# A change to a kernel

A Trainium2 kernel in Tile. Each change is traced through the code before it is run; then its result is given, and at the end why.

## The inputs

From the reference program:

~~~python
D_MODEL = 1024
BATCH = 1
SEQ = 1024
DEPTH = 1
PLE_DIM = 256
HEAD_DIM = 64
FOX_HEADS = 8
SB_HEADS = 8
FOX_WIDTH = FOX_HEADS * HEAD_DIM
SB_WIDTH = SB_HEADS * HEAD_DIM
D_FF = 2816
Q_BLOCK = 128
EPS = 1e-6
FORGET_BIAS_INIT = 2.0
IN_SIZES = (FOX_WIDTH, FOX_WIDTH, FOX_WIDTH, FOX_HEADS, SB_WIDTH, SB_WIDTH, SB_WIDTH, D_MODEL, D_MODEL)
IN_WIDTH = 3 * FOX_WIDTH + FOX_HEADS + 3 * SB_WIDTH + 2 * D_MODEL
kernel_name = "hybrid_fox_stickbreak_macaron_ple"
_drawn_inputs = setup_inputs
def setup_inputs(seed: int = 0) -> dict:
    key = jax.random.key(seed)
    ks = jax.random.split(key, 24)
    def w(k, shape, fan_in):
        return jax.random.normal(k, shape, jnp.float32) * (fan_in ** -0.5)
    def gain(k, shape):
        return 1.0 + 0.05 * jax.random.normal(k, shape, jnp.float32)
    L = DEPTH
    return {
        "x": jax.random.normal(ks[0], (BATCH, SEQ, D_MODEL), jnp.float32),
        "p": jax.random.normal(ks[1], (DEPTH, BATCH, SEQ, PLE_DIM), jnp.float32),
        "ffn1_norm": gain(ks[2], (L, D_MODEL)),
        "ffn1_w_gate": w(ks[3], (L, D_MODEL, D_FF), D_MODEL),
        "ffn1_w_up": w(ks[4], (L, D_MODEL, D_FF), D_MODEL),
        "ffn1_w_down": w(ks[5], (L, D_FF, D_MODEL), D_FF),
        "mix_norm": gain(ks[6], (L, D_MODEL)),
        "w_in": w(ks[7], (L, D_MODEL, IN_WIDTH), D_MODEL),
        "forget_bias": FORGET_BIAS_INIT + 0.1 * jax.random.normal(ks[8], (L, FOX_HEADS), jnp.float32),
        "q_norm": gain(ks[9], (L, HEAD_DIM)),
        "k_norm": gain(ks[10], (L, HEAD_DIM)),
        "w_branch_fox": w(ks[11], (L, FOX_WIDTH, D_MODEL), FOX_WIDTH),
        "w_branch_sb": w(ks[12], (L, SB_WIDTH, D_MODEL), SB_WIDTH),
        "w_out": w(ks[13], (L, D_MODEL, D_MODEL), D_MODEL),
        "ffn2_norm": gain(ks[14], (L, D_MODEL)),
        "ffn2_w_gate": w(ks[15], (L, D_MODEL, D_FF), D_MODEL),
        "ffn2_w_up": w(ks[16], (L, D_MODEL, D_FF), D_MODEL),
        "ffn2_w_down": w(ks[17], (L, D_FF, D_MODEL), D_FF),
        "ple_norm": gain(ks[18], (L, D_MODEL)),
        "w_ple_gate": w(ks[19], (L, D_MODEL, D_MODEL), D_MODEL),
        "w_ple_proj": w(ks[20], (L, PLE_DIM, D_MODEL), PLE_DIM),
    }
def setup_inputs(seed=0):
    import zlib
    import numpy as np
    out = dict(_drawn_inputs(seed))
    spreads = {}
    factors = {'ffn1_norm': 2.688,
     'forget_bias': 33.536,
     'q_norm': 7.221,
     'k_norm': 7.121,
     'ffn2_norm': 3.37,
     'ple_norm': 56.208}
    for name, (base, spread) in spreads.items():
        noise = np.random.default_rng([zlib.crc32(name.encode()), seed]).standard_normal(out[name].shape)
        drawn = base * np.exp(spread * noise) if base else spread * noise
        out[name] = __import__('jax').numpy.asarray(drawn.astype(out[name].dtype))
    for name, factor in factors.items():
        out[name] = (out[name] * factor).astype(out[name].dtype)
    return out
~~~

## The kernel

This version passes the check below. Parts that the changes do not touch are left out, as marked.

~~~python
from contextlib import ExitStack
from itertools import chain as seq, islice
import types
import concourse.bass as bass
import concourse.tile as tile
from concourse import mybir
from concourse._compat import with_exitstack
from concourse.masks import make_identity
F32 = mybir.dt.float32
F32R = mybir.dt.float32r
BF16 = mybir.dt.bfloat16
AF = mybir.ActivationFunctionType
# ... lines 13 to 15 left out
P = 128
S = 1024
# ... lines 18 to 27 left out
BUFS = {"X": 2, "H": 4, "RAW": 2, "WH": 3, "WL": 3, "T": 6, "GF": 2, "RN": 2,
        "Q": 2, "KH": 2, "KL": 2, "Y": 2, "PT": 4}
# ... lines 30 to 37 left out
):
    nc = tc.nc
    cp = ctx.enter_context(tc.tile_pool(name="const", bufs=1))
    st = ctx.enter_context(tc.tile_pool(name="stats", bufs=4))
    sb = ctx.enter_context(tc.tile_pool(name="sb", bufs=2))
# ... lines 43 to 48 left out
    def slot(tag, shape, dt=F32):
        pad = -shape[-1] % 16
        t = sb.tile([*shape[:-1], shape[-1] + pad], dt, tag=tag, bufs=BUFS[tag], name=nm(tag))
        return t[:, :, :shape[-1]] if pad else t
    def stat(shape, tag, bufs=4):
# ... lines 54 to 67 left out
    def order(key, ins):
        prev = last.get(key)
# ... lines 70 to 90 left out
    def wload(pieces, nk, n, tags=("WH", "WL"), eng_lo=nc.gpsimd):
        return wsplit(wraw_load(pieces, nk, n), nk, n, tags, eng_lo)
    def wraw_load(pieces, nk, n, tag="RAW"):
        raw = slot(tag, [P, nk, n])
        c = 0
        for src in pieces:
            w = src.shape[-1]
            nc.sync.dma_start(raw[:, :, c:c + w], src)
            c += w
        return raw
    def wsplit(raw, nk, n, tags=("WH", "WL"), eng_lo=nc.gpsimd):
        hi = whigh(raw, nk, n, tags[0])
        return hi, wlow(raw, hi, nk, n, tags[1], eng_lo)
    def whigh(raw, nk, n, tag):
        hi = slot(tag, [P, nk, n], F32R)
        order("wh", nc.scalar.copy(hi[:], raw[:]))
        return hi
    def wlow(raw, hi, nk, n, tag, eng_lo=nc.gpsimd):
# ... lines 109 to 113 left out
        for part in parts:
            ins = eng_lo.tensor_sub(lo[part], raw[part], f(hi[part]))
# ... lines 116 to 139 left out
    def scratch():
        return {"t": [slot("PT", [P, 2, 512]) for _ in range(2)], "n": 0}
    def norm_begin(X, i, half, q, tags=("Q", "Q", "KH", "KH")):
# ... lines 143 to 180 left out
    def norm_high(N, k):
        if "B" not in N:
            N["B"] = [slot("H", [P, 2, 4, 512], F32R) for _ in range(2)]
        nc.scalar.copy(N["B"][k // 4][:, 0, k % 4, :], N["x"][:, k, :])
    def norm_low(N, k, eng=nc.vector):
        B = N["B"][k // 4]
        eng.tensor_sub(B[:, 1, k % 4, :], N["x"][:, k, :], f(B[:, 0, k % 4, :]))
    def rows_begin(X, gB):
        return {"rows": True, "x": X, "g": gB, "h": {}, "r": {}}
    def spread(gB):
        ones = slot("T", [1, P])
# ... lines 192 to 198 left out
    def busy(n):
        if not zero:
            zero.append(slot("T", [P, 512], BF16))
            nc.vector.memset(zero[0][:], 0.0)
            return
        ps = bank("av")
        for _ in range(n):
            pe(nc.tensor.matmul(ps[:], zero[0][:, 0:P], zero[0][:], start=True, stop=True))
# ... lines 207 to 224 left out
    def rows_high(N, t, new_bank):
        cs = slice(t * P, (t + 1) * P)
        N["v"] = N.get("v", {})
        N["v"][t] = [turn(N["h"][t], b, new_bank()) for b in range(2)]
        for b in range(2):
            nc.scalar.copy(N["B"][b][:, 0, :, cs], N["v"][t][b])
    def rows_low(N, t):
        cs = slice(t * P, (t + 1) * P)
        for b, v in enumerate(N["v"].pop(t)):
            nc.vector.tensor_sub(N["B"][b][:, 1, :, cs], v, f(N["B"][b][:, 0, :, cs]))
# ... lines 235 to 264 left out
    def up_begin(N, X, gi, F, i):
# ... lines 266 to 270 left out
        elif i == 5:
            F.load(1)
    def up_step(N, X, dst, F, i, t):
# ... lines 274 to 276 left out
        elif i == 4:
# ... lines 278 to 282 left out
        elif i == 5:
            if t == 0:
                norm_sum(N[0], bank("pt"))
            elif t == 2:
# ... lines 287 to 291 left out
        elif i == 6:
            finished(X, dst, 1, t)
            if t == 0:
                norm_mul(N[0], 7)
                N[0]["q"]["t"].append(slot("Y", [P, 2, 512]))
# ... lines 297 to 334 left out
    HOMES = {"12": ("T",) * 4, 3: "H", 5: "X", 6: "H", 7: ("T",) * 4, 4: "X"}
    UP_TAGS = {"raw": {0: ("GF", "RN"), 1: ("WH", "WH"), 2: ("RAW", "RAW"), 3: ("WH", "WH"), 4: ("KH", "KL")}, "sum": {1: "WH", 2: "KL", 3: "KL"}, "hl": ("WL", "WL", "WL", "KL") + ("PT",) * 4 + ("WL", "WL", "WL", "PT"), "B": HOMES}
# ... lines 337 to 346 left out
    def make_down(wdown, hid, chunks, scale, sum_tags):
        D_ = {}
        OP = {}
        A_ = {}
# ... lines 351 to 364 left out
        def wd_sums(c, m):
# ... lines 366 to 368 left out
            elif m == 2:
                D_[c, "t2"] = [slot(sum_tags[1], [P, 2, 512])[:, 0:j1 - j0, :] for j0, j1 in pairs(c)]
                wd_sub(D_[c, "t2"], D_[c, 1, 1], D_[c, "t1"])
            elif m == 3:
                wd_sub(D_[c, 0, 1], D_[c, 1, 1], D_[c, 0, 1])
            else:
                wd_sub(D_[c, 1, 0], D_[c, 1, 0], D_[c, "t2"])
        def load_hid(c, i, held=None):
            raw = A_[c, i] = []
            tags = (("GF", "RN"), ("KH", "KL"), ("Q", "Q"))[(7 * c + i) % 3]
            for (j0, j1), tag in zip(pairs(c), tags):
                if held is not None and j1 == chunks[c][1]:
                    j1 -= 1
                t = slot(tag, [P, 2, 512])[:, 0:j1 - j0, :]
                nc.sync.dma_start(t, hid[j0:j1, :, PR[i][0], :].rearrange("j p n -> p j n"))
                raw.append(t)
            if held is not None:
                raw.append(held)
        def operand(c, i, which, k, src):
            if (c, i) not in OP:
                OP[c, i] = slot("H", [P, 2, 4, 512], F32R), slot("H", [P, 2, 4, 512], F32R)
            o = OP[c, i][which]
            n = src.shape[1]
            split(o[:, 0, k:k + n, :], o[:, 1, k:k + n, :], src, nc.scalar, nc.vector)
            return k + n
        def prep(c, i):
            wt = D_[c, *((0, 0), (1, 0), ("t2",), ("t1",), (1, 1), (0, 1), (1, 0))[i]]
            for which, src in ((1, wt), (0, A_.pop((c, i), ()))):
                k = 0
                for s in src:
                    k = operand(c, i, which, k, s)
            if c + 1 < len(chunks):
                if i == 3:
                    wd_block(c + 1, 0, 0, ("WH", "WH"))
                    wd_block(c + 1, 1, 0, (("RAW", "RAW"), ("WL", "WL"))[(c + 1) % 2])
                elif i == 5:
                    wd_block(c + 1, 0, 1, ("T", "T"))
                    wd_block(c + 1, 1, 1, ("T", "T"))
        def product(c, i, X):
            g = 0 if i in (0, 2, 5, 6) else 1
            fresh = i in (0, 1, 3)
            if fresh:
                groups[g] = [bank(t) for t in (("sc", "sc", "sc", "av"), ("pt", "pf", "pt", "pf"))[g]]
            act, wt = OP.pop((c, i))
            nk = chunks[c][1] - chunks[c][0]
            half, d = PR[i][2]
            def matmuls(t):
                n = 0
                for a, b in ((0, 0), (0, 1), (1, 0)):
                    for k in range(nk):
                        pe(nc.tensor.matmul(groups[g][t][:], wt[:, b, k, t * P:(t + 1) * P], act[:, a, k, :], start=(fresh and n == 0), stop=(i in (6, 1, 4) and n == 3 * nk - 1), skip_group_check=True))
                        n += 1
            def evict(t):
                xs = X[half][:, d * 4 + t, :]
                if scale == 1.0:
                    nc.vector.tensor_add(xs, groups[g][t][:], xs)
                else:
                    nc.vector.scalar_tensor_tensor(xs, groups[g][t][:], scale, xs, ALU.mult, ALU.add)
            return matmuls, evict
        def sums(c, i):
# ... lines 429 to 438 stand in the diff
        B = {}
        W, hls, E = {}, {}, {}
        turns = {"hl": 0}
        def load(n):
            W[n] = {"r": [slot(t, [P, 4, 256]) for t in tags["raw"].get(n, (("WH", "WH"), ("KH", "KL"))[n % 2])]}
            for kh in range(2):
                nc.sync.dma_start(W[n]["r"][kh][:], src(n)[:, 4 * kh:4 * kh + 4, :])
        def part(n, m):
            r = W[n]["r"]
            one, two = slice(0, P), slice(P, 256)
            if m == 6 or m == 5 and "s" in W[n]:
                return W[n]["s"][:, m - 5]
            return {1: r[0][:, :, one], 5: r[0][:, :, two], 7: r[0][:, :, two], 2: r[1][:, :, one], 3: r[1][:, :, one], 4: r[1][:, :, two]}[m]
        def plain(f_, half, parts=(0, 1), out=True):
            if parts[0] == 0:
                bank_of["plain", f_] = bank(("pt", "pf")[f_])
            ps = bank_of["plain", f_]
            i = 12 * parts[0]
            for kh in parts:
                hl, rb = hls[0, ((1, 2), (5, 4))[f_][kh]], B[("12", 3)[kh]] if half else N[0]["B"][kh]
                for a, b in ((0, 0), (1, 0), (0, 1)):
                    for k in range(4):
                        pe(nc.tensor.matmul(ps[:], hl[:, a, k, :], right(rb, b, k), start=(i == 0), stop=(i == 23)))
                        i += 1
            if i == 24 and out:
                silu(f_, half)
        def silu(f_, half):
            if 0 not in E:
                E[0] = [slot(t, [P, 2, 512]) for t in ("GF", "RN")]
            nc.scalar.activation(E[0][f_][:, half, :], bank_of.pop(("plain", f_))[:], first_fn)
            if first_done is not None and half:
                first_done(0, f_, E[0][f_])
        def sums(n, eng=nc.gpsimd, split_=False):
            a21 = part(n, 5)
            W[n]["s"] = slot(tags["sum"].get(n, "RAW"), [P, 2, 4, P])
            eng.tensor_add(part(n, 5), a21, part(n, 4))
            eng.tensor_sub(part(n, 6), part(n, 5), part(n, 1))
            if not split_:
                third_sum(n, eng)
        def third_sum(n, eng):
            eng.tensor_sub(part(n, 7), part(n, 1), part(n, 7))
        def last_sum(n, eng=nc.gpsimd):
            eng.tensor_sub(part(n, 2), part(n, 2), part(n, 6))
        def prep(n, m, eng=nc.vector):
            if m == (2 if n == 3 else 1) and n > 2:
                sums(n, nc.vector if n == 3 else nc.gpsimd)
            k = turns["hl"]
            turns["hl"] += 1
            tag = tags["hl"][k] if k < len(tags["hl"]) else tags.get("cycle", ("WL", "WL", "WL", "Q", "Q", "PT"))[k % 6]
            hl = hls[n, m] = slot(tag, [P, 2, 4, P], F32R)
            split(hl[:, 0], hl[:, 1], part(n, m), nc.scalar, eng)
            if m == 2 and n > 2:
                last_sum(n)
            if m == 3:
                if n + 2 < nm_:
                    load(n + 2)
                elif over is not None:
                    over(n + 2 - nm_)
        bank_of = {}
        def product(n, m, cols=slice(0, 512)):
# ... lines 499 to 503 left out
            hl = hls[n, m]
# ... lines 505 to 507 left out
            for a, b in ((0, 0), (0, 1), (1, 0)):
                for k in range(4):
                    pe(nc.tensor.matmul(ps[:, cols], hl[:, a, k, :], right(B[m], b, k)[:, cols], start=(first and i == 0), stop=(final and i == 11), skip_group_check=True))
                    i += 1
            return ps
        def home(m):
            tag = tags["B"][m]
# ... lines 515 to 521 left out
        def rows():
            return "rows" in N[0]
        def cut(t, a, j):
            return t[:, a, :, j * P:(j + 1) * P] if rows() else t[:, a, j:j + 1, :]
        def pieces(m, a, j):
            t = B[m]
            if not isinstance(t, list):
                return [(slice(0, 4), cut(t, a, j))]
            if rows():
# ... lines 531 to 539 left out
        def w(j, i):
            if rows():
# ... lines 542 to 546 left out
        def diff(j):
            if not rows():
                return h0(j, 0)
            if ("t1", j // 2) not in C:
                C["t1", j // 2] = slot(("RN", "GF")[j // 2], [P, 2, 4, P])
            return C["t1", j // 2][:, j % 2]
        def combo_a(j):
            if j == 0:
                B[1], B[2] = N[0]["B"]
                B[3] = home(3)
                B["12"] = home("12")
            if rows():
                C["w", j] = slot(tags["w"][j], [P, 2, 4, P])
                for i in range(2):
                    C["turn"] = C.get("turn", 0) + 1
                    nc.scalar.copy(w(j, i), turn(N[1]["h"][j], i, bank(("pf", "av", "pf", "sc", "pt", "av", "pt", "sc")[C["turn"] - 1])))
            else:
                norm_mul(N[1], j)
                norm_mul(N[1], j + 4)
            high("12", j, w(j, 0))
            high(3, j, w(j, 1))
        def combo_b(j, eng=None):
            if eng is not None:
                low("12", j, w(j, 0), eng)
            else:
                low(3, j, w(j, 1))
        def combo_t(j):
            if j == 0:
                B[5] = home(5)
            d = diff(j)
            if rows():
                nc.vector.tensor_sub(d, w(j, 0), f(cut(B[1], 0, j)))
                nc.vector.tensor_sub(d, d, f(cut(B[1], 1, j)))
            else:
                nc.vector.tensor_sub(d, w(j, 0), d)
            high(5, j, d)
        def combo_l(j):
            low(5, j, diff(j))
        def combo_u(j):
            nc.vector.tensor_sub(w(j, 0), w(j, 1), w(j, 0))
            nc.vector.tensor_sub(w(j, 1), w(j, 1), diff(j))
            if j == 0:
                B[6] = home(6)
            high(6, j, w(j, 1))
        def combo_s(j, m):
            if m == 6:
                low(6, j, w(j, 1))
                return
            if j == 0:
                B[7] = home(7)
            high(7, j, w(j, 0))
            low(7, j, w(j, 0))
        def combo_d(j):
            if rows():
                nc.vector.tensor_sub(w(j, 0), f(cut(B[2], 0, j)), w(j, 1))
                nc.vector.tensor_add(w(j, 0), w(j, 0), f(cut(B[2], 1, j)))
            else:
                nc.vector.tensor_sub(w(j, 0), h0(j, 1), w(j, 1))
        def combo_e(j):
            if j == 0:
                B[4] = home(4)
            high(4, j, w(j, 0))
            low(4, j, w(j, 0))
        def begin(s):
            if s == 0:
                sums(2, nc.vector, True)
            elif s == 1:
                for q in range(4):
                    combo_s(q, 7)
            elif s == 2:
# ... lines 617 to 642 stand in the diff
            elif m == 6:
                nc.scalar.copy(e1[:, 1, :], ps[:])
            elif m == 7:
                nc.scalar.copy(e2[:, 1, :], ps[:])
                nc.vector.tensor_add(e2[:, 1, :], e2[:, 1, :], U.bank_of[n, "d"][:])
            elif m == 2:
                nc.vector.tensor_add(e1[:, 0, :], e1[:, 0, :], ps[:])
            elif m == 3:
                nc.vector.tensor_add(e1[:, 1, :], e1[:, 1, :], ps[:])
            if not up:
                if m == 7:
                    nc.scalar.activation(e2[:, 1, :], e2[:, 1, :], AF.Silu)
                elif m == 4:
                    nc.scalar.activation(e2[:, 0, :], ps[:], AF.Silu)
                elif m == 3:
                    nc.scalar.activation(e1[:], e1[:], AF.Silu)
                return
            g1, g2 = E[n - 1]
            if m == 7:
                nc.vector.tensor_mul(g2[:, 1, :], g2[:, 1, :], e2[:, 1, :])
            elif m == 4:
                nc.vector.tensor_mul(g2[:, 0, :], g2[:, 0, :], ps[:])
                nc.sync.dma_start(hid[j, :, 1:3, :], g2[:])
            elif m == 3:
                nc.vector.tensor_mul(g1[:], g1[:], e1[:])
                nc.sync.dma_start(hid[j, :, 0, :], g1[:, 0, :])
        def hidden_sums(n, tags):
            j = n // 2
            block_sums(hid[j], *E[n - 1], tags)
            del E[n], E[n - 1]
        down = make_down(wdown, hid, [(0, 4), (4, 7), (7, 11)], 0.5, ("Y", "PT"))
        manual[0] = True
        with tc.manual_schedule():
            U.evict = evict
            entry(U)
            for s, (n, m) in enumerate(seqn):
                evict(n, m, U.product(n, m))
                U.begin(s)
                if s + LA < len(seqn):
                    U.prep(*seqn[s + LA])
                if n % 2 and m == (4 if n == 1 else 3) and n < nm_ - 1:
                    hidden_sums(n, ("PT", "PT"))
                if s + LA < len(seqn):
                    if seqn[s + LA] == (nm_ - 2, 3):
                        down.wd_block(0, 0, 0, ("WH", "WH"))
                        down.load_hid(0, 0)
                if (n, m) == (nm_ - 1, 7):
                    down.wd_block(0, 1, 0, ("RAW", "RAW"))
                    down.load_hid(0, 1)
                    down.prep(0, 0)
                elif (n, m) == (nm_ - 1, 3):
                    down.wd_block(0, 0, 1, ("T", "T"))
                    down.wd_block(0, 1, 1, ("T", "T"))
            down.load_hid(0, 2)
            X = [slot("X", [P, KD, 512]) for _ in range(2)][::-1]
            def load_resid(half):
                for b in range(2):
                    load_res(X, resid, half, b)
# ... lines 701 to 703 left out
            for s, (c, i) in enumerate(steps):
# ... lines 705 to 711 left out
                if s == 0:
# ... lines 713 to 716 left out
                    hidden_sums(nm_ - 1, ("KH", "KL"))
# ... lines 718 to 733 left out
    def wload_nat(w, cols, tags=(("WH", "WL"), ("WH", "WL")), eng_lo=nc.gpsimd):
        n = sum(b - a for a, b in cols)
        return [wload([kp(w)[:, 4 * kh:4 * kh + 4, a:b] for a, b in cols], 4, n, tags[kh], eng_lo) for kh in range(2)]
    ALT = (("T", "GF"), ("T", "RN"))
# ... lines 738 to 740 left out
    NAT = (("WH", "WL"), ("WH", "WL"))
    def mix_nat(cols, tags):
        n = sum(b - a for a, b in cols)
# ... lines 744 to 788 left out
    def fox_qk_units(pair, cell, tags=NAT, sq_tag="PT", new_bank=fill_bank):
        add_load(cell, lambda: mix_nat([(FQ + pair * P, FQ + pair * P + P), (FK + pair * P, FK + pair * P + P)], tags))
        def unit(t):
            weights(cell)
            if t == 0:
                cell["n"] = [slot("RN", [P, 4, 2, 2, HD]) for _ in range(2)]
# ... lines 795 to 811 left out
    def new_stacks():
        return slot("Q", [P, S], F32R), slot("KH", [P, S], F32R), slot("KL", [P, S], F32R)
    def fill_stacks(stacks, ps, cs, gain=None):
        Q, KH, KL = stacks
        a, b = slice(0, HD), slice(HD, P)
        if gain is None:
            nc.scalar.copy(KH[:, cs], ps[:])
            nc.vector.tensor_sub(KL[:, cs], ps[:], f(KH[:, cs]))
        else:
            nc.scalar.activation(KH[:, cs], ps[:], AF.Copy, scale=gain[:])
            nc.vector.scalar_tensor_tensor(KL[:, cs], ps[:], gain[:], f(KH[:, cs]), ALU.mult, ALU.subtract)
        for dst, src in ((Q[a, cs], KH[a, cs]), (Q[b, cs], KL[a, cs]), (KH[a, cs], KH[b, cs]), (KL[a, cs], KL[b, cs])):
# ... lines 824 to 849 left out
    def g_units(m, new_bank=fill_bank, raw=False):
        cell = {}
        if raw:
            raw_gates.append(m)
        add_load(cell, lambda: wload([kp(win)[:, :, GFOX + m * P:GFOX + m * P + P]], KD, P))
        def unit(half):
            ps = new_bank()
            yield from feat_steps(ps, half, weights(cell))
            g = slot("PT", [P, 512])
            order("act", nc.scalar.copy(g[:], ps[:]) if raw else nc.scalar.activation(g[:], ps[:], AF.Sigmoid))
            nc.sync.dma_start(gd[m, :, half * 512:half * 512 + 512], g[:])
        return [(24 * 0.216, unit(0)), (24 * 0.216, unit(1))]
    def p_units(d, pT, new_bank):
        cell = {}
        add_load(cell, lambda: wload([kp(w_ple_proj[0])[:, :, d * 512:d * 512 + 512]], 2, 512))
        def fetch():
# ... lines 866 to 877 left out
        def unit(t):
# ... lines 879 to 887 left out
            if half == 0:
                cell["o"] = slot("PT", [P, 2, 512])
# ... lines 890 to 894 left out
        return [(0.0, fetch())] + [(0.0, operand(k)) for k in range(2)] + units if d == 0 else units
# ... lines 896 to 919 left out
    def forget_sums(run):
        to = slot("GF", [P, 2, P])
# ... lines 922 to 930 left out
        fs = slot("PT", [NH, 2, 512])
# ... lines 932 to 947 left out
    def scores(step, fill):
        step["pr"] = []
        Q, KH, KL = step["st"]["st"]
        fox = step["fox"]
        def row(i):
# ... lines 953 to 955 left out
            T = slot("T", [P, S])
            if fox:
# ... lines 958 to 960 left out
                nc.gpsimd.tensor_add(T[:, d0:n], fb[:, d0:n], mask_fox[:])
                nm_ = 0
            else:
                G = slot(("GF", "RN")[i % 2], [P, S])
            for a in range(na) if fox else range(na - 1, -1, -1):
                c0, c1 = a * w, (a + 1) * w
                ps = bank("sc")
                q = Q[:, i * P:(i + 1) * P]
                pe(nc.tensor.matmul(ps[:, :w], q, KH[:, c0:c1], start=True, stop=False))
                pe(nc.tensor.matmul(ps[:, :w], q, KL[:, c0:c1], start=False, stop=True))
                if fox:
                    for x0, x1, add in ((c0, min(c1, d0), fb), (max(c0, d0), c1, T)):
                        if x0 < x1:
                            nc.vector.tensor_tensor_reduce(T[:, x0:x1], add[:, x0:x1], ps[:, x0 - c0:x1 - c0], -1.0, m[:, nm_ - 1:nm_] if nm_ else 3e38, ALU.add, ALU.min, m[:, nm_:nm_ + 1])
                            nm_ += 1
                else:
                    nc.scalar.activation(G[:, c0:c1], ps[:, :w], AF.Sigmoid, scale=-(HD ** -0.5))
                    nc.scalar.activation(T[:, c0:c1], ps[:, :w], AF.Sigmoid, scale=HD ** -0.5)
            if fox:
                nc.scalar.activation(T[:, :n], T[:, :n], AF.Exp, bias=m[:, nm_ - 1:nm_], scale=-1.0, accum_out=l[:])
                nc.vector.reciprocal(l[:], l[:])
                nc.gpsimd.tensor_mul(T[:, :n], T[:, :n], l[:].broadcast_to([P, n]))
            else:
                nc.gpsimd.affine_select(T[:, d0:n], T[:, d0:n], [[-1, P]], ALU.is_ge, 0.0, base=-1, channel_multiplier=1)
                def part(kp, T=T, G=G, n=n, d0=d0):
# ... lines 986 to 999 left out
                    nc.gpsimd.tensor_mul(T[:, c0:c1], T[:, c0:c1], G[:, c0 + 1:c1 + 1])
                pend.extend((step["id"], -kp, lambda kp=kp, part=part: part(kp)) for kp in range(step["c"], -1, -1))
                pend.sort(key=lambda e: e[:2])
            step["pr"].append(T)
# ... lines 1004 to 1010 left out
    def apply(step, fill):
# ... lines 1012 to 1016 left out
        def transposes(kpair):
# ... lines 1018 to 1025 left out
            pt = slot("PT", [P, 2, 512], F32R)
# ... lines 1027 to 1069 left out
        Y = step["y"]
        hh = step["head"] % 2
        ys = Y["t"][hh * HD:(hh + 1) * HD, c * 256:(c + 1) * 256]
        nc.scalar.copy(ys, av[HD:P, :256])
        def add():
# ... lines 1075 to 1077 left out
            if hh == 1 and c % 2 and not step["last"]:
                cs = slice(c // 2 * 512, c // 2 * 512 + 512)
                hi = slot("PT", [P, 512], F32R)
                a = nc.scalar.copy(hi[:], Y["t"][:, cs])
                b = nc.vector.tensor_sub(Y["t"][:, cs].bitcast(F32R), Y["t"][:, cs], f(hi[:]))
# ... lines 1083 to 1085 left out
                nc.sync.dma_start(yd[Y["idx"], 0][:, cs], f(hi[:]))
                nc.sync.dma_start(yd[Y["idx"], 1][:, cs], Y["t"][:, cs])
# ... lines 1088 to 1090 left out
    NG = 6
    def mix_start():
        mx["v"], mx["qk"] = {}, {}
        mx["u1"] = v_units(FV + 256, NH, mx["v"], wide_bank)
        tags = (("T", "Y"), ("T", "Y"))
        mx["u2"] = fox_qk_units(FOX_PAIRS[0], mx["qk"], tags, "KH", wide_bank)
# ... lines 1097 to 1102 left out
        def load_qk(i):
            if i == 0:
                raws["qk"] = [wraw_load(pieces[2 + kh], 4, 256, ("KH", "KL")[kh]) for kh in range(2)]
        cycle = ("WL", "WL", "WL", "Q", "Q", "PT")
        hl = ["WL", "WL", "WL", "KL"] + ["PT"] * 4 + ["WL", "WL", "WL", "PT"]
        hl += [cycle[k % 6] for k in range(12, 7 * NG - 6)] + ["WL", "WH", "WH", "Q"]
        tags_g = {"raw": UP_TAGS["raw"], "sum": UP_TAGS["sum"], "hl": hl,
                  "B": {"12": "H", 3: "H", 5: "X", 6: ("T",) * 4, 7: ("T", "T", "Y", "Y"), 4: "X"}}
        F = make_up(N, lambda n: kp(win)[:, :, GFOX + n * 256:GFOX + n * 256 + 256], NG, tags_g, AF.Sigmoid, gate_out, load_qk)
        E = F.E
        def evict(n, m, ps):
            if m == 1:
                E[n] = [slot(t, [P, 2, 512]) for t in ("GF", "RN")]
            e1, e2 = E[n]
            if m == 1:
                nc.scalar.copy(e1[:, 0, :], ps[:])
            elif m == 6:
                nc.scalar.copy(e1[:, 1, :], ps[:])
            elif m == 7:
# ... lines 1122 to 1124 left out
            elif m == 2:
                nc.vector.tensor_add(e1[:, 0, :], e1[:, 0, :], ps[:])
            elif m == 3:
# ... lines 1128 to 1130 left out
            elif m == 4:
# ... lines 1132 to 1138 left out
        def end():
            up_first(N, F)
            seqn = up_order(NG)
            L = len(seqn)
            for s, (n, m) in enumerate(seqn):
                evict(n, m, F.product(n, m))
                F.begin(s)
                if s + 4 < L:
                    F.prep(*seqn[s + 4])
                if s == L - 16:
                    raws["v"] = [wraw_load(pieces[kh], 4, 256 + NH, "PT") for kh in range(2)]
                elif s == L - 5:
                    mx["v"]["w"] = [wsplit(raws["v"][kh], 4, 256 + NH, ("T", "WL")) for kh in range(2)]
                elif s == L - 2:
# ... lines 1153 to 1155 left out
            B0, B1 = N[0]["B"], (F.B["12"], F.B[3])
# ... lines 1157 to 1160 left out
    def attention():
# ... lines 1162 to 1186 left out
        wk = slot("KL", [P, 6, NT * NH])
# ... lines 1188 to 1193 left out
        uq2, g12 = fox_qk_units(fox_pairs[2], qk[2]), g_units(12, raw=True)
        uq3, vy = fox_qk_units(fox_pairs[3], qk[3]), v_units(SV, 0, vs0)
        g13, s8, s9 = g_units(13, raw=True), sst(8), sst(9)
# ... lines 1197 to 1218 left out
        def load_fb(h):
            if h < 8:
                head = fox_pairs[h // 2] * 2 + h % 2
                fbs[h]["t"] = slot("GF", [P, S])
# ... lines 1223 to 1226 left out
        for h in range(16):
            fox = h < 8
            if h % 2 == 0:
                idx = fox_pairs[h // 2] if fox else 4 + (h - 8) // 2
                ys[h // 2] = {"t": slot("Y", [P, S]), "idx": idx}
# ... lines 1232 to 1234 left out
            total = sum(u[0] for u in fill[h])
# ... lines 1236 to 1246 left out
            for c in range(4):
                load_y(*Y_AT.get((h, c), ()))
# ... lines 1249 to 1252 left out
                rows = scores(step, take)
                turns = apply(prev.pop(0), take) if len(prev) == 2 else iter(())
                next(rows)
                run(islice(turns, (1, 2, 1, 1)[c]))
                run(rows)
                run(turns)
                prev.append(step)
            take(True)
        rest = seq(*[g for _, g in fox_branch[5:]])
        for step in prev:
            run(apply(step, lambda: run(islice(rest, 6))))
        flush()
        run(rest)
        yt = ys[7]["t"]
        for half in range(2):
            cs = slice(half * 512, half * 512 + 512)
            split(yT[1][0][:, 3, cs], yT[1][1][:, 3, cs], yt[:, cs], nc.scalar, nc.vector)
    yT = []
    A = []
    Y_AT = {(13, 0): (0, 0, range(4)), (14, 2): (0, 1, range(4)), (15, 0): (1, 0, range(4, 6)), (15, 1): (1, 1, range(4, 6)), (15, 2): (1, 0, (6,)), (15, 3): (1, 1, (6,))}
    def load_y(g=None, b=None, ks=()):
        if g is None:
            return
        if len(yT) == g:
            yT.append([None, None])
        if yT[g][b] is None:
            yT[g][b] = slot("H" if g or b else "X", [P, 4, S], F32R)
        for k in ks:
            nc.sync.dma_start(f(yT[g][b][:, k % 4, :]), yd[k, b])
    def branch_steps(ps, g, m, half, w):
        i = 0
        for k in range(4):
            for a, b in ((0, 0), (0, 1), (1, 0)):
                pe(nc.tensor.matmul(ps[:], w[a][:, k, :], yT[g][b][:, k, half * 512:half * 512 + 512], start=(i == 0), stop=(i == 11)))
                i += 1
                yield 0.216
    def gated(dst, ps, gate, m, half):
        nc.sync.dma_start(dst, gd[gate * KD + m, :, half * 512:half * 512 + 512])
        nc.vector.tensor_mul(dst, dst, ps[:])
    def fox_branch_units():
        cells = [{} for _ in range(5)]
        for m in range(5):
            add_load(cells[m], lambda m=m: wload([kp(w_branch_fox[0])[:, :, m * P:(m + 1) * P]], 4, P))
        def unit(m, half):
            if half == 0:
                A.append(slot(("Q", "KH", "KL", "Y", "GF")[m], [P, S]))
            a = A[m]
            ps = bank("pf")
            yield from branch_steps(ps, 0, m, half, weights(cells[m]))
            gated(a[:, half * 512:half * 512 + 512], ps, 0, m, half)
        return [(12 * 0.216, unit(m, half)) for m in range(5) for half in range(2)]
    N = []
    xs = x[0].rearrange("(k p) n -> k p n", p=P)
    def first_entry(F):
        X = [slot("X", [P, 4, D]) for _ in range(2)]
        def load_x(t):
            nc.sync.dma_start(X[t // 4][:, t % 4, :], x_rows[0, t * P:(t + 1) * P, :])
        load_x(0)
        nc.scalar.activation(stat([P, 1], "ss")[:], mhalf[:, 0:1], AF.Silu)
        gB = slot("PT", [P, D])
        nc.scalar.dma_start(gB[0:1, :], ffn1_norm[0].unsqueeze(0))
        N.append(rows_begin(X[0], gB))
# ... lines 1315 to 1321 stand in the diff
        F.load(0)
        for t in range(4, NT):
            load_x(t)
        F.load(1)
        for i, gain in enumerate((mix_norm, ffn2_norm, ple_norm)):
            nc.sync.dma_start(gains[:, i, :], gain[0])
# ... lines 1328 to 1334 stand in the diff
        F.prep(0, 1)
        rows_high(N[0], 2, ps2)
        rows_low(N[0], 1)
        rows_high(N[0], 3, ps2)
        rows_low(N[0], 2)
        rows_stat(N[1], 0, "Y")
        rows_low(N[0], 3)
        F.prep(0, 2)
        rows_stat(N[1], 1, "Y")
        F.plain(0, 0, (0,))
        rows_mul(N[1], 0)
        rows_stat(N[1], 2, "PT")
        rows_mul(N[1], 1)
        F.prep(0, 5)
        rows_stat(N[1], 3, "PT")
        F.prep(0, 4)
        F.plain(0, 0, (1,), False)
        rows_mul(N[1], 2)
        F.a(0)
        F.b(0, nc.vector)
        F.b(0)
        rows_mul(N[1], 3)
        F.a(1)
        F.b(1, nc.vector)
        F.b(1)
        F.silu(0, 0)
        F.sums(1, nc.vector)
        F.load(2)
        for i in range(2):
            F.plain(1, 0, (i,))
            F.a(2 + i)
            F.b(2 + i, nc.vector)
            F.b(2 + i)
            F.prep(1, 1 + i)
        F.prep(1, 5)
        ps = F.product(1, 1)
        F.t(0)
        F.evict(1, 1, ps)
        F.t(1)
        F.l(0)
        ps = F.product(1, 2)
        F.t(2)
        F.prep(2, 1)
        F.l(1)
        F.t(3)
        F.l(2)
        F.evict(1, 2, ps)
        F.l(3)
        F.plain(0, 1)
        for fn in (F.u, lambda j: F.s(j, 6)):
            for j in range(2):
                fn(j)
        F.prep(2, 2)
        F.plain(1, 1)
        for fn in (F.u, lambda j: F.s(j, 6)):
# ... lines 1390 to 1396 stand in the diff
    nc.sync.dma_start(gqk[HD:P, :], k_norm[0].unsqueeze(1))
    nc.vector.tensor_scalar(gqk[0:HD, :], gqk[0:HD, :], HD ** -0.5, None, ALU.mult)
    attention()
    od = dp.tile([4, P, 7, 512], F32, name="branch_sums")
    xm = dp.tile([KD, P, S], F32, name="x_mix")
    xe = dp.tile([KD, P, S], F32, name="x_end")
    for m in range(5, KD):
        w = wload([kp(w_branch_fox[0])[:, :, m * P:(m + 1) * P]], 4, P)
        A.append(slot(("RN", "Q", "KH")[m - 5], [P, S]))
        for half in range(2):
            ps = bank(("sc", "sc", "sc", "pf", "pt", "pf")[2 * (m - 5) + half])
            run(branch_steps(ps, 0, m, half, w))
            gated(A[m][:, half * 512:half * 512 + 512], ps, 0, m, half)
    oproj = make_down(w_out[0].rearrange("(j k p) n -> k p j n", k=2, p=P), od, [(0, 4)], 1.0, ("WH", "PT"))
    Xm = [slot("X", [P, KD, 512]) for _ in range(2)][::-1]
    gs = {}
    def load_gate(m):
        gs[m] = slot(("T", "T", "T", "T", "KL", "Q", "T", "T")[m], [P, 2, 512])
        nc.sync.dma_start(gs[m][:], gd[KD + m].rearrange("p (h n) -> p h n", h=2))
        if KD + m in raw_gates:
            nc.scalar.activation(gs[m][:], gs[m][:], AF.Sigmoid)
    load_gate(0)
    w = wload([kp(w_branch_sb[0])[:, :, 0:P]], 4, P)
    for m in range(KD):
        nw = None
        if m + 1 < KD:
            load_gate(m + 1)
            nw = wload([kp(w_branch_sb[0])[:, :, (m + 1) * P:(m + 2) * P]], 4, P)
        if 1 < m < 6:
            load_res(Xm, xd, *((1, 1), (1, 0), (0, 0), (0, 1))[m - 2])
        if m == 4:
            oproj.wd_block(0, 0, 0, ("Y", "Y"))
        elif m == 6:
            oproj.prep(0, 0)
        elif m == 7:
            oproj.wd_block(0, 1, 0, ("RAW", "RAW"))
        g = gs[m]
        for half in range(2):
            ps = ps1()
            run(branch_steps(ps, 1, m, half, w))
            nc.vector.tensor_mul(g[:, half, :], g[:, half, :], ps[:])
            nc.vector.tensor_add(g[:, half, :], g[:, half, :], A[m][:, half * 512:half * 512 + 512])
            if m % 2 == 0 and half == 0:
                oproj.operand(0, 0, 0, m // 2, g[:, 0:1, :])
        if m % 2 and m < KD - 1:
            nc.sync.dma_start(od[m // 2, :, 1:3, :], g[:])
            block_sums(od[m // 2], gs[m - 1], g, ("PT", "PT"))
        w = nw
    N = []
    def second_entry(F):
        oproj.wd_block(0, 0, 1, ("T", "T"))
        oproj.load_hid(0, 1, gs[7][:, 0:1, :])
        nc.sync.dma_start(od[3, :, 2, :], gs[7][:, 1, :])
        oproj.prep(0, 1)
        oproj.wd_block(0, 1, 1, ("WL", "WL"))
        s12 = block_sums(od[3], gs[6], gs[7], ("PT", "PT"), nc.vector)
        oproj.load_hid(0, 2, s12[:, 1:2, :])
        for i in range(7):
# ... lines 1455 to 1460 left out
                for t in range(4):
                    matmuls(t)
                oproj.wd_sums(0, 1)
                oproj.wd_sums(0, 2)
                oproj.prep(0, 2)
                for t in range(4):
                    evict(t)
                continue
            up_begin(N, Xm, 1, F, i)
            for t in range(4):
                matmuls(t)
                evict(t)
                if t == 1 and 1 < i < 6:
                    oproj.sums(0, i + 1)
                up_step(N, Xm, xm, F, i, t)
        up_first(N, F)
    def ple_start():
        N, Xs, T = [], [], {}
        tags_p = {"raw": UP_TAGS["raw"], "sum": UP_TAGS["sum"], "hl": UP_TAGS["hl"], "cycle": ("WL", "WL", "WL", "PT", "PT", "PT"),
                  "B": {"12": "H", 3: "H", 5: "X", 6: ("T",) * 4, 7: "H", 4: "X"}}
        def fetch(n, i, tag, x=False):
            t = T[(n, i, "x") if x else (n, i)] = slot(tag, [P, 2, 512])
            nc.sync.dma_start(t[:], (xe if x else pd)[2 * n + i].rearrange("p (h n) -> p h n", h=2))
        def finish(n, i, h=slice(0, 2), cols=slice(0, 512), add_in_dma=True):
            e = E[n][i][:, h, cols]
            nc.vector.tensor_mul(e, e, T[n, i][:, h, cols])
            if add_in_dma:
                nc.gpsimd.dma_start(e, xe[2 * n + i].rearrange("p (h n) -> p h n", h=2)[:, h, cols], accum_op=ALU.add)
            else:
                nc.vector.tensor_add(e, e, T[n, i, "x"][:, h, cols])
                store(n, i, h, cols)
        def store(n, i, h=slice(0, 2), cols=slice(0, 512)):
            nc.sync.dma_start(out[0, (2 * n + i) * P:(2 * n + i + 1) * P, :].rearrange("p (h n) -> p h n", h=2)[:, h, cols], E[n][i][:, h, cols])
        F = make_up(N, lambda n: kp(w_ple_gate[0])[:, :, n * 256:n * 256 + 256], 4, tags_p, AF.Sigmoid)
        E = F.E
        h0, h1 = slice(0, 1), slice(1, 2)
        def evict(n, m, ps):
            if m == 1:
                E[n] = [slot(t, [P, 2, 512]) for t in ({2: ("Y", "Y"), 3: ("KH", "KH")}.get(n, ("GF", "RN")))]
            e1, e2 = E[n]
            if m == 1:
                nc.scalar.copy(e1[:, 0, :], ps[:])
            elif m == 6:
                nc.scalar.copy(e1[:, 1, :], ps[:])
            elif m == 7:
                nc.scalar.copy(e2[:, 1, :], ps[:])
                nc.vector.tensor_add(e2[:, 1, :], e2[:, 1, :], F.bank_of[n, "d"][:])
                nc.scalar.activation(e2[:, 1, :], e2[:, 1, :], AF.Sigmoid)
            elif m == 2:
                nc.vector.tensor_add(e1[:, 0, :], e1[:, 0, :], ps[:])
                if n == 3:
                    nc.scalar.activation(e1[:, 0, :], e1[:, 0, :], AF.Sigmoid)
            elif m == 3:
                nc.vector.tensor_add(e1[:, 1, :], e1[:, 1, :], ps[:])
                hs = h1 if n == 3 else slice(0, 2)
                nc.scalar.activation(e1[:, hs], e1[:, hs], AF.Sigmoid)
            elif m == 4:
                nc.scalar.activation(e2[:, 0, :], ps[:], AF.Sigmoid)
# ... lines 1519 to 1525 stand in the diff
            if not Xs:
                Xs.extend(X)
            up_begin(N, X, 2, F, i)
        def end():
            fetch(0, 0, "T")
            fetch(0, 1, "T")
            up_first(N, F)
            seqn = up_order(4)
            for s, (n, m) in enumerate(seqn[:-1]):
                evict(n, m, F.product(n, m))
                F.begin(s)
                if s + 4 < len(seqn):
                    F.prep(*seqn[s + 4])
                for fn, *args in AT.get(s, ()):
                    fn(*args)
            for cols in (slice(0, 256), slice(256, 512)):
                ps = F.product(3, 4, cols)
                nc.scalar.activation(E[3][1][:, 0, cols], ps[:, cols], AF.Sigmoid)
                finish(3, 1, h0, cols, False)
        return types.SimpleNamespace(begin=begin, step=lambda i, t: up_step(N, Xs, xe, F, i, t), end=end)
    ffn(N, ffn2_w_gate, ffn2_w_up, ffn2_w_down, xm, ad[1], UP_TAGS, second_entry, ple_start())
_INS = ["x", "x_rows", "p", "ffn1_norm", "ffn1_w_gate", "ffn1_w_up", "ffn1_w_down", "mix_norm", "w_in",
        "forget_bias", "q_norm", "k_norm", "w_branch_fox", "w_branch_sb", "w_out", "ffn2_norm",
        "ffn2_w_gate", "ffn2_w_up", "ffn2_w_down", "ple_norm", "w_ple_gate", "w_ple_proj"]
_OUTS = [((1, 1024, 1024), "float32")]
def kernel(**inputs):
    import numpy as _np
    import concourse.bacc as _bacc
    import concourse.tile as _tile
    from concourse import mybir as _mybir
    from concourse.bass_utils import run_bass_kernel_spmd as _run
    nc = _bacc.Bacc("TRN2", target_bir_lowering=False, num_devices=1, dynamic_dma_scratch_size=1024)
    arrays, args = {}, []
    for name in _INS:
        a = inputs[name.split("_rows")[0]]
        if name in ("x", "p"):
            a = _np.swapaxes(a, -1, -2)
        elif name in ("mix_norm", "ffn2_norm", "ple_norm"):
            a = _np.swapaxes(_np.reshape(a, (1, KD, P)), 1, 2)
        a = _np.ascontiguousarray(a)
        arrays[f"in_{name}_dram"] = a
        args.append(nc.dram_tensor(f"in_{name}_dram", a.shape, _mybir.dt.from_np(a.dtype), kind="ExternalInput").ap())
    for i, (shape, dtype) in enumerate(_OUTS):
        dt = _mybir.dt.from_np(_np.dtype(dtype))
        args.append(nc.dram_tensor(f"out_{i}_dram", shape, dt, kind="ExternalOutput").ap())
    with _tile.TileContext(nc) as tc:
        tile_hybrid_decoder_layer(tc, *args)
    r = _run(nc, [arrays], core_ids=[0])
    got = tuple(r.results[0][f"out_{i}_dram"] for i in range(len(_OUTS)))
    return _np.ascontiguousarray(_np.swapaxes(got[0], 1, 2))
~~~

## The check

Each version is built for the chip and then run in the instruction-level simulator with its race detector on. The run must end, and the outputs must be finite and agree with the reference within bounds. A version can fail by a data race, a semaphore race, a deadlock, NaN or inf, wrong values, a read of memory that it has not written, or a refusal by the build. The simulator fills memory that was never written with NaN and refuses most reads of bytes that still belong to an earlier tile. Tile gives a tile its slot at its first write; tiles of one tag take their slots in the order in which the code first writes them, while other ready work may be reordered; a deadlock over slots is found when the kernel is built. The race detector takes semaphore waits and drains, with what follows from them, as order. Queue order serves between TensorE's matmuls and transposes, except in the row-tile case below; on another engine it does not order a compute instruction's write after an earlier compute instruction's read, whatever the distance. It also counts as data races, when nothing orders them, two engines on one PSUM bank and 32-partition quadrant, reads included; two matmuls from different row tiles of one tiling mode into one bank and quadrant; and two Pool instructions in which different Q7 cores both read or both write the same 16 partitions, the cores being counted from each operand's start partition. A wait on an engine's compute instruction covers its earlier compute instructions. Most reads of SBUF or PSUM bytes last written under another tensor's name are refused, padding included.

## Change 1, to the kernel above

~~~diff
--- before.py
+++ after.py
@@ -429,10 +429,12 @@
             if c and i < 2 or i in (3, 4):
                 wd_sums(c, (1, 2, None, 3, 4)[i])
         return types.SimpleNamespace(sums=sums, wd_block=wd_block, wd_sums=wd_sums, load_hid=load_hid, operand=operand, prep=prep, product=product, chunks=chunks)
-    def up_order(nm_):
+    def up_order(nm_, rows=False):
         seqn = [(2, 1), (1, 5), (2, 2), (1, 6), (2, 6), (1, 7), (2, 5), (1, 3), (2, 7), (1, 4)]
+        if rows:
+            seqn.insert(-1, (3, 1))
         for n in range(3, nm_ - 1):
-            seqn += [(n, 1), (n - 1, 4), (n, 2), (n - 1, 3), (n, 6), (n, 5), (n, 7)]
+            seqn += [(n, 1)][rows and n == 3:] + [(n - 1, 4), (n, 2), (n - 1, 3), (n, 6), (n, 5), (n, 7)]
         n = nm_ - 1
         return seqn + [(n, 1), (n - 1, 4), (n, 2), (n, 6), (n, 5), (n, 7), (n - 1, 3), (n, 3), (n, 4)]
     def make_up(N, src, nm_, tags, first_fn, first_done=None, over=None):
@@ -617,26 +619,28 @@
                 last_sum(1, nc.vector)
             elif s == 3:
                 third_sum(2, nc.vector)
-            elif s == 7:
+            elif s == (10 if rows() else 7):
                 last_sum(2, nc.vector)
+            d_at, e_at = ((3, 4, 5, 6), (6, 7, 8, 9)) if rows() else ((2, 2, 5, 5), (5, 6, 7, 8))
             for j in range(4):
-                if s == (j + 2 if rows() else 2 + j // 2):
+                if s == d_at[j]:
                     combo_d(j)
-            if 3 < s < 8:
-                combo_e(s - 4)
+            for j in range(4):
+                if s == e_at[j]:
+                    combo_e(j)
         return types.SimpleNamespace(a=combo_a, b=combo_b, t=combo_t, l=combo_l, u=combo_u, s=combo_s, load=load, prep=prep, sums=sums, last_sum=last_sum, plain=plain, silu=silu, product=product, begin=begin, E=E, B=B, bank_of=bank_of)
     def ffn(N, wg, wu, wd, resid, hid, tags, entry, tail):
         wsrc = [kp(w[0]) for w in (wg, wu)]
         wdown = wd[0].rearrange("(j k p) n -> k p j n", k=2, p=P)
         LA = 4
         nm_ = 2 * NF
-        seqn = up_order(nm_)
+        seqn = up_order(nm_, "w" in tags)
         U = make_up(N, lambda n: wsrc[n % 2][:, :, n // 2 * 256:n // 2 * 256 + 256], nm_, tags, AF.Silu)
         E = U.E
         def evict(n, m, ps):
             up, j = n % 2, n // 2
             if m == 1:
-                E[n] = [slot(t, [P, 2, 512]) for t in (("GF", "RN"), ("Y", "Y"))[up]]
+                E[n] = [slot(t, [P, 2, 512]) for t in tags.get("E", {}).get(n, (("GF", "RN"), ("Y", "Y"))[up])]
             e1, e2 = E[n]
             if m == 1:
                 nc.scalar.copy(e1[:, 0, :], ps[:])
@@ -1315,7 +1319,7 @@
         N.append(rows_begin(X[1], gB))
         N[0]["B"] = [slot("H", [P, 2, 4, 512], F32R) for _ in range(2)]
         busy(0)
-        busy(6)
+        busy(8)
         spread(N[0]["g"])
         for t in range(1, 4):
             load_x(t)
@@ -1328,7 +1332,7 @@
         for t in range(4):
             rows_stat(N[0], t, ("PT", "WL", "WL", "PT")[t], True)
             rows_mul(N[0], t)
-        busy(4)
+        busy(10)
         rows_high(N[0], 0, ps1)
         rows_high(N[0], 1, ps1)
         rows_low(N[0], 0)
@@ -1390,7 +1394,7 @@
             for j in range(2, 4):
                 fn(j)
         F.prep(1, 6)
-    tags = {"raw": {1: ("KH", "KL")}, "sum": {}, "w": ("Q", "Q", "KH", "KL"), "hl": ("WL", "WL", "WL", "WH") + ("PT",) * 4 + ("WL", "WL", "WL", "PT"), "B": {"12": "X", 3: ("T",) * 4, 5: "H", 6: "H", 7: "X", 4: "X"}}
+    tags = {"raw": {1: ("KH", "KL")}, "sum": {}, "w": ("Q", "Q", "KH", "KL"), "E": {3: ("T", "T")}, "hl": ("WL", "WL", "WL", "WH") + ("PT",) * 4 + ("WL", "WL", "WL", "PT"), "B": {"12": "X", 3: ("T",) * 4, 5: "H", 6: "H", 7: "X", 4: "X"}}
     ffn(N, ffn1_w_gate, ffn1_w_up, ffn1_w_down, xs, ad[0], tags, first_entry, mix_start())
     gqk = cp.tile([P, 1], F32, name="gqk")
     nc.sync.dma_start(gqk[0:HD, :], q_norm[0].unsqueeze(1))
@@ -1519,7 +1523,7 @@
         F.evict = evict
         late = (slice(0, 512), False)
         AT = {6: [(fetch, 1, 0, "Q"), (fetch, 1, 1, "WH")], 7: [(finish, 0, 0)], 8: [(finish, 0, 1), (fetch, 3, 0, "Q", True), (fetch, 2, 1, "T")],
-              9: [(fetch, 3, 0, "T")], 10: [(finish, 1, 0)], 11: [(finish, 1, 1), (fetch, 3, 1, "Q"), (store, 0, 0)], 12: [(store, 0, 1), (fetch, 3, 1, "GF", True)],
+              9: [(fetch, 3, 0, "T"), (fetch, 3, 1, "KL", True)], 10: [(finish, 1, 0)], 11: [(finish, 1, 1), (fetch, 3, 1, "Q"), (store, 0, 0)], 12: [(store, 0, 1)],
               13: [(finish, 2, 1), (fetch, 2, 0, "RAW"), (fetch, 2, 0, "RAW", True)], 14: [(finish, 3, 0, h0, *late), (store, 1, 0)], 15: [(store, 1, 1)],
               16: [(finish, 3, 1, h1, *late)], 17: [(store, 2, 1), (finish, 2, 0, slice(0, 2), *late), (finish, 3, 0, h1, *late)]}
         def begin(i, X):
~~~

### Trace

1. The hunks in order.
- `up_order` takes `rows`. With it, (3,1) is inserted before the last of the ten base entries and dropped from the n=3 block.
- `begin`: for rows, `last_sum(2, ...)` moves from s=7 to s=10, `combo_d` from s=2..5 to 3..6, and `combo_e` from s=4..7 to 6..9. The non-rows values are 2,2,5,5 and 5,6,7,8, so `combo_e` moves one step later there too.
- `ffn` passes `"w" in tags`, and E[n] may take its tags from `tags["E"]`.
- `busy(6)` becomes `busy(8)` and `busy(4)` becomes `busy(10)`: TensorE matmuls into bank "av".
- `tags` gains E[3] = ("T","T").
- In `ple_start`, the fetch (3,1,"x") moves from s=12 on "GF" to s=9 on "KL".

2. The new order for ffn1. `[(n, 1)][rows and n == 3:]` slices with True or False, which is legal. Positions: 0 (2,1), 1 (1,5), 2 (2,2), 3 (1,6), 4 (2,6), 5 (1,7), 6 (2,5), 7 (1,3), 8 (2,7), 9 (3,1), 10 (1,4), 11 (2,4), 12 (3,2), 13 (2,3), 14 (3,6). Only positions 9 and 10 have swapped. For other n, and for rows=False, nothing is dropped. No product is lost or doubled.

3. Does B[4] exist before (1,4)? The product (1,4) is at s=10, and `combo_e(3)` runs in `begin(9)`. Each `combo_e(j)` follows `combo_d(j)`: 3→6, 4→7, 5→8, 6→9. `combo_d` overwrites w(j,0) after `combo_s(q, 7)` at s=1 has read it. In the non-rows form, d is (2,2,5,5) and e is (5,6,7,8), while the product (1,4) is at s=9, so B[4] is complete. That closes the value order.

4. Moving `combo_e` lengthens the life of `C["w", j]`. Its tags are `"w": ("Q", "Q", "KH", "KL")`, so w(0) and w(1) fill both slots of "Q", since BUFS gives Q 2. Does anything else ask for "Q" while they live? `prep` takes `tags["hl"][k]`, then the cycle `("WL", "WL", "WL", "Q", "Q", "PT")` at k % 6. The "hl" of ffn1 has 4+4+4 = 12 entries, so k=12, 13, 14 are WL, k=15 and 16 are Q, and k=17 is PT.

5. The value of k at s=0. The entry's preps are (0,1), (0,2), (0,5), (0,4), (1,1), (1,2), (1,5), (2,1), (2,2), (1,6): ten, k=0..9. The loop preps `seqn[s + 4]` with k = 10+s. So k=15 falls at s=5, for (3,1), and k=16 at s=6, for (1,4).

6. Before the change, at s=5: `combo_e(0)` had run at s=4, ending w(0), so one Q slot was free. At s=6, `combo_e(1)` had run at s=5. The two requests fitted exactly.

7. After the change, at s=5: `begin(5)` runs only `combo_d(2)`. Then prep(3,1) executes `split(hl[:, 0], hl[:, 1], part(n, m), nc.scalar, eng)` into a new "Q" tile. Both Q slots still hold w(0) and w(1). The release of w(0) must follow `high(4, j, w(j, 0))` and `low(4, j, w(j, 0))` of `combo_e(0)`, written in `begin(6)`, after this prep.

8. Can `combo_e(0)` get past the blocked prep? The code is inside `with tc.manual_schedule():`, whose name says that the written order is kept. The body of `high` is left out, but the later operations share ScalarE and VectorE with the prep: its high copy is on ScalarE, and its low subtraction is on VectorE and needs that copy. The Trainium skill's page on PSUM gives both queues as strict FIFO. With ScalarE waiting at the copy and VectorE at the subtraction, whichever of the two runs `combo_e(0)`'s reads cannot reach them. The copy waits for the release, and the release waits for instructions behind the copy: a cycle over the Q slots. The k=16 request at s=6 meets the same thing with w(1), ended only at s=7.

9. `last_sum(2)` at s=10. It does `eng.tensor_sub(part(n, 2), part(n, 2), part(n, 6))`, and parts 2 and 3 are the same bytes, `r[1][:, :, one]`. The operand of (2,3) is therefore the subtracted value. For n=1 the sum is at s=2 and prep(1,3) at s=3. For n=2, prep(2,3) is at s=13−4=9, so the split now reads the block before the subtraction at s=10. Before, the subtraction was at s=7. Had the run got this far, product 3 of n=2 would use the plain block, putting finite wrong sums into 128 gate columns over half the tokens. This fault is certain in value, but comes later than step 7.

10. T slots. B[3] takes four of six. `zero` and the `ones` of `spread` are early tiles, ended before E[3] is written. E[3] then fits, and it ends with `hidden_sums(3)`, long before the `wd_block` loads on "T". A T tile of [P, S] has the 4096 bytes of [P, 2, 512]. This closes by count.

11. PSUM chains. Evictions of m=1, 6, 7 and 4 show a running bank per n, so n=1, 2 and 3 are open together at s=9. The tag choice is in lines 499 to 503, left out. The "sc" group shows three concurrent banks, but no verdict rests on this.

12. `busy`: more repeats of `start=True, stop=True` matmuls into one "av" bank by the same engine. They read the zeroed tile written by memset in `busy(0)`. The values are unused, so this closes.

13. `ple_start`: the residual for (3,1) goes to "KL" at s=9. It is read by `finish(3, 1, h0, cols, False)` and `finish(3, 1, h1, ...)` through `T[n, i, "x"]`, both after s=9. The name and shape are the same. KL has two slots, and the raw tiles of n=3 and n=1 use it earlier. The sources of all KL tiles there are not all printed, so this stays unranked.

14. Weighing: the slot cycle at s=5 of ffn1 comes first and stops the build; step 9's wrong operand lies behind it. If the builder were free to move `combo_e(0)` ahead, wrong values would follow instead. The forecast is a deadlock over the Q slots found when the kernel is built.

Verdict before the run: it deadlocks (chance of passing: 4 in 100).

### Result

The version deadlocked.

~~~text
DeadlockException: Deadlock detected!
Tile KL_105_644 (needed by I-646, InstDMACopy from kernel.py::447) is waiting for a slot of tag 'KL' of pool 'sb' (bufs=2); all of that tag's slots are held by KL_15_139, KL_75_407.
Tile Q_107_682 (needed by I-683, InstTensorCopy from kernel.py::86) is waiting for a slot of tag 'Q' of pool 'sb' (bufs=2); all of that tag's slots are held by Q_59_309, Q_62_329.
If the tiles on a line above must be live at the same time, raise bufs= for their tag or give some of them another tag.
  line 1575, in kernel: with _tile.TileContext(nc) as tc:
~~~

## Trying a fix

Step 7 found it: Q_107_682, needed by I-683, is prep(3,1)'s tile, and Q_59_309 and Q_62_329 are w(0) and w(1). KL_105_644, the second half of load(3), waits behind that until prep(1,4) frees raw 1. Step 9's late `last_sum(2)` needs mending too.

~~~diff
--- before.py
+++ after.py
@@ -620,7 +620,7 @@
             elif s == 3:
                 third_sum(2, nc.vector)
-            elif s == (10 if rows() else 7):
+            elif s == (9 if rows() else 7):
                 last_sum(2, nc.vector)
-            d_at, e_at = ((3, 4, 5, 6), (6, 7, 8, 9)) if rows() else ((2, 2, 5, 5), (5, 6, 7, 8))
+            d_at, e_at = ((3, 4, 5, 6), (5, 6, 7, 8)) if rows() else ((2, 2, 5, 5), (5, 6, 7, 8))
             for j in range(4):
                 if s == d_at[j]:
~~~

`begin` precedes `prep` in each step, so `combo_e` ends w(0) at s=5 and w(1) at s=6, just before each Q request. Each d still precedes its e, and B[4] is complete before s=10. Prep(1,4) then frees KL before sums(3) at s=8. `last_sum(2)` at s=9 precedes prep(2,3). The main risk is the left-out PSUM bank choice with three blocks open at s=9; the T and later KL slots fit by count. A pass is likely. Chance of passing: 80 in 100.

The patched version passed the check.

The pass, in the simulator and not run on a chip, confirms that the Q and KL waits now end and that the left-out PSUM choice holds. The patch cures the fault. For rows it gives up one of the two steps by which `combo_e` was delayed and one of the three by which `last_sum(2)` was; the `combo_d` shift and the swapped order stay. The `last_sum` hunk was not tested alone.

## Why change 1 failed

The rule comes from BUFS ("Q": 2) and the message: a tile waits for a slot, and when all of that tag's slots are held by tiles whose last reads cannot run until the waiter has run, none comes free. That the reads are written later is not enough: in the patched version too, the KL half of `load(3)` at s=3 waits for the reads of `prep(1,4)` at s=6, and they run because nothing keeps them behind that DMA. Before the change, `begin(4)` and `begin(5)` wrote the last reads of w(0) and w(1) one step ahead of the requests at k=15 and k=16. That one step was all the room that a delay had.

On a chip. The build stops while the instructions are being ordered, so no program exists and nothing reaches a chip.

The trace in hindsight. The forecast was right. Steps 6 and 7 decided it, from a count of k that holds on recount. "Fitted exactly" in step 6 is too tight: `begin(5)` precedes `prep` at s=5, so before the change the last reads of both w(0) and w(1) were written ahead of the first request. Step 9's second fault is real by the code: `begin(10)` follows `prep` of (2,3) at s=9, and the patched version writes that sum in `begin(9)`, ahead of the prep; the wrong values themselves were not run.

Step 8 rested partly on the left-out body of `high` and on the name `manual_schedule`; the message confirms the Q stall. Step 13 left KL open; the KL wait in the message is a DMA of `load`, not the `fetch` of `ple_start`, and the patched version keeps that fetch on "KL" and passes, which closes the doubt.

One statement of step 13 is false: the raw tiles of n=3 and n=1 do not use KL in `ple_start`, since `UP_TAGS["raw"]` gives both ("WH", "WH"). Of the tags in `tags_p`, KL serves the sums of n=2 and n=3, the fourth "hl" entry and the second raw half of n=4, which that product of four blocks never loads. The forecast does not rest on it.

To carry over. When a change makes later the last read of a tile in a hand-ordered schedule, find each later request for that tile's tag, the turns of a cyclic tag list included, and check that the last read is written before the request that needs its slot, or can run while that request waits; check too that a delayed in-place sum still precedes the split that reads it.
